# A change to a kernel

A Trainium2 kernel in raw Bass. Each change is traced through the code before it is run; then its result is given, and at the end why.

## The inputs

From the reference program:

~~~python
D_MODEL = 1024
BATCH = 1
SEQ = 256
DEPTH = 1
HEAD_DIM = 64
MOBA_HEADS = 8
DSA_HEADS = 8
N_HEADS = MOBA_HEADS + DSA_HEADS
MIX_WIDTH = N_HEADS * HEAD_DIM
MOBA_WIDTH = MOBA_HEADS * HEAD_DIM
DSA_WIDTH = DSA_HEADS * HEAD_DIM
MOBA_BLOCK = 256
MOBA_TOPK = 3
IDX_HEADS = 4
IDX_DIM = 64
DSA_TOPK_MAX = 256
N_BUCKETS = 32
MAX_DISTANCE = 4096
PEER_HEADS = 8
PEER_NKEYS = 128
PEER_EXPERTS = PEER_NKEYS * PEER_NKEYS
PEER_DKEY = 256
PEER_TOPK = 16
Q_CHUNK = 128
T_CHUNK = 128
EPS = 1e-6
PROJ_SIZES = (MOBA_WIDTH, MOBA_WIDTH, MOBA_WIDTH, DSA_WIDTH, DSA_WIDTH, DSA_WIDTH,
              IDX_HEADS * IDX_DIM, IDX_DIM, IDX_HEADS)
PROJ_WIDTH = 3 * MOBA_WIDTH + 3 * DSA_WIDTH + IDX_HEADS * IDX_DIM + IDX_DIM + IDX_HEADS
DEPTH_2 = 2
N_MIXERS = 2
ROPE_THETA = 10000.0
NORM_EPS = 1e-6
Q_BLOCK = 128
NSA_Q_HEADS = D_MODEL // HEAD_DIM
NSA_KV_HEADS = 4
NSA_GROUP = NSA_Q_HEADS // NSA_KV_HEADS
CMP_BLOCK = 32
CMP_STRIDE = 16
CMP_HIDDEN = 4 * HEAD_DIM
SEL_BLOCK = 64
def setup_inputs(seed=0):
    out = dict(first_inputs(seed))
    for name, value in second_inputs(seed + 1).items():
        if name != "x":
            out[name + "_2"] = value
    return out
def setup_inputs(seed=0):
    import zlib
    import numpy as np
    out = dict(_drawn_inputs(seed))
    spreads = {}
    factors = {'norm_attn': 7.068,
     'norm_ffn': 6.368,
     'norm_final': 7.559,
     'nsa_phi_b1_2': 44.17,
     'nsa_phi_b2_2': 41.144,
     'swa_sinks_2': 12.721,
     'ada_b_2': 3.611,
     'norm_g_2': 2.931,
     'nsa_cmp_pe_2': 4.271}
    for name, (base, spread) in spreads.items():
        noise = np.random.default_rng([zlib.crc32(name.encode()), seed]).standard_normal(out[name].shape)
        drawn = base * np.exp(spread * noise) if base else spread * noise
        out[name] = __import__('jax').numpy.asarray(drawn.astype(out[name].dtype))
    for name, factor in factors.items():
        out[name] = (out[name] * factor).astype(out[name].dtype)
    return out
~~~

## The kernel

This version passes the check below. Parts that the changes do not touch are left out, as marked.

~~~python
from contextlib import ExitStack
import numpy as np
import concourse.bass as bass
from concourse import mybir
F32 = mybir.dt.float32
F32R = mybir.dt.float32r
BF16 = mybir.dt.bfloat16
I32 = mybir.dt.int32
U32 = mybir.dt.uint32
ALU = mybir.AluOpType
ACT = mybir.ActivationFunctionType
AX = mybir.AxisListType.X
P = 128
D = 1024
DB = D // P
T = 256
TT = T // P
# ... lines 18 to 25 left out
HIGHS = 4
LEAD = 4
PEER_HEADS, NKEYS, TOPK = 8, 128, 16
# ... lines 29 to 42 left out
FIRST_CHUNK = {}
CHUNKS = 0
for _name, _n in STREAM:
    FIRST_CHUNK[_name] = CHUNKS
    CHUNKS += _n
LAST_OF_Y = [FIRST_CHUNK["out1"] + 7, FIRST_CHUNK["v"] + NKEYS - 1, FIRST_CHUNK["out2"] + 7, FIRST_CHUNK["mlp2"] + 63,
             FIRST_CHUNK["out3"] + 7, FIRST_CHUNK["mlp3"] + 63]
# ... lines 50 to 57 stand in the diff
SH1, SC1, G1, SH2, SC2, G2 = range(6)
ADA_VECS = 18
# ... lines 60 to 92 left out
    first = [16, 23, 32, 46, 64, 91, 128, 182]
# ... lines 94 to 100 left out
A_XN = 0
# ... lines 102 to 141 left out
A_RAW = 5120
# ... lines 143 to 152 left out
A_TURN = 18944
# ... lines 154 to 164 left out
A_SINK = 27624
A_NF = 27648
# ... lines 167 to 172 stand in the diff
A_ACC3 = {15: A_WIN, 16: A_WIN + D, 14: A_WIN + 2 * D, 17: A_WIN + 3 * D}
ADA_ORDER = [*range(5), 12, 13, 5, *A_ACC2, 15, 16, 14, 17]
ADA_ROWS = {0: A_Y, 1: A_ACC + 5 * D, 4: 6 * D}
ADA_BEFORE = dict(start=0, qk1=DB, mixer1=2 * DB, out1=3 * DB, wq=4 * DB, peer=6 * DB, layer2=7 * DB, mlp2=13 * DB)
def two_blocks(nc, a):
    ctx = ExitStack()
    with ctx:
        def sb(name, shape, dt=F32):
            return ctx.enter_context(nc.sbuf_tensor(name, shape, dt))
# ... lines 182 to 185 left out
        S = Sem()
# ... lines 187 to 201 left out
        HT = at("ht", "ht", [P, DB, T])
        HTL = at("ht_low", "ht", [P, DB, T], F32R)
        HTH = at("ht_high", "hth", [P, DB, T], F32R)
# ... lines 205 to 209 left out
        X = sb("X", [P, TT, D])
# ... lines 211 to 214 left out
        small = sb("small", [P, 80])
# ... lines 216 to 221 left out
        gate = sb("gate", [P, 4, DB])
        iw = sb("iw", [P, 2, 4])
        negmax = sb("negmax", [P, 2, 4])
        sums = sb("sums", [P, 2, 4])
# ... lines 226 to 231 stand in the diff
        pickT = sb("pickT", [P, 4, T])
        banks = ctx.enter_context(nc.psum_tensor("banks", [P, 8, 512], F32))
        bias_rows = nc.dram_tensor("bias_rows", (16, ROW_COLS), F32, kind="Internal")
        ident = const[:, C_IDENT:C_IDENT + P]
# ... lines 236 to 253 left out
        XN = A(A_XN, TT, D)
        ZN = A(A_Y2, TT, D)
        XN2 = A(A_HIDDEN, TT, D)
# ... lines 257 to 268 left out
        def y_wait(engine, n, t, hf):
            if t and hf:
                engine.wait_ge(S["chunk_used"], LAST_OF_Y[n] + 1)
# ... lines 272 to 278 left out
        def xt(n, b):
            return banks[:, xt_bank(n, b), (b % 2) * T:(b % 2 + 1) * T]
        SUM_BANK = {0: 5, 1: 5, 2: 7, 3: 5, 4: 5, 5: 7, 6: 3, 7: 6, 8: 7, 9: 7, 10: 6}
# ... lines 282 to 295 left out
        PR = A(A_P, 2, 4, T)
# ... lines 297 to 305 left out
        GA = arena[:, :].rearrange("p (j t) -> p j t", j=NKEYS)
        ROPE_POS, ROPE_ANG, ROPE_RND, COS, SIN = (onehot[:].rearrange("p s w q c -> p (s w q c)")[:, i * T:(i + 1) * T] for i in range(5))
        Q2 = A(A_Q, DB, T)
        RAW = A(A_RAW, 3, T)
        KD = A(A_KD, 8, T)
        KC, VC = A(A_KC, 2, T), A(A_VC, 2, T)
# ... lines 312 to 314 left out
        TURN = A(A_TURN, T)
# ... lines 316 to 318 left out
        PACKED = A(A_P, 2, 4, T)[:, :, 0, 0:P]
# ... lines 320 to 323 left out
        WIKH, WIKL = narrow[:, 0], narrow[:, 1]
        NARROW_T = A(A_SCORE, T)
        WGH, WGL = narrow[:, 0, :, 0:48], narrow[:, 1, :, 0:48]
        RELU = A(A_RELU, 2, T)
# ... lines 328 to 350 left out
        chunk = FIRST_CHUNK
        OUTS = {}
        n_out = 0
        for name, n in [("qk1", 18), ("wq", 16), ("u", NKEYS), ("nsa", 16), ("up2", 32), ("swa", 10), ("up3", 32)]:
# ... lines 355 to 360 stand in the diff
            sp.dma_start(cvec[:], a["cvec"]).then_inc(S["c_loaded"], 16)
            sp.dma_start(X[:], a["x"].rearrange("a (t p) d -> p (a t) d", p=P)).then_inc(S["x_loaded"], 16)
            def load_chunk(c, more=0):
                s = c % SLOTS
                sp.wait_ge(S["chunk_used"], more + (c - SLOTS + 1))
                src = a["stream"][c] if isinstance(more, int) else a["stream"][bass.ds(more + c, 1)].rearrange("o p n -> (o p) n")
                sp.dma_start(ring[:, s, :], src).then_inc(S[f"slot{s}"], 16)
            def load_ada(i, slots, used, chunk_of_ada, landed, more=0):
                if used is not None:
                    sp.wait_ge(S["ada_used"], more + used)
                src = a["ada"][chunk_of_ada] if isinstance(more, int) else \
                    a["ada"][bass.ds(more + chunk_of_ada, 1)].rearrange("o p n -> (o p) n")
                sp.dma_start(A(slots[i % 2], D), src).then_inc(S[f"{landed}{i % 2}"], 16)
            for c in range(2 * DB):
# ... lines 375 to 378 left out
                sp.dma_start(A(ADA_START[c % STARTS], D), a["ada"][k if kind == "row" else DB + k]).then_inc(S[f"ada1_slot{c % STARTS}"], 16)
# ... lines 380 to 395 left out
            def load_ada_att1(k):
                slot = k % len(ADA_ATT1)
                sp.dma_start(A(ADA_ATT1[slot], D), a["ada"][3 * DB + k]).then_inc(S[f"ada_att1_slot{slot}"], 16)
# ... lines 399 to 483 left out
            for t in range(TT):
                for hf in range(2):
                    sp.wait_ge(S["x_ready"], x_group(6, t, hf))
                    sp.dma_start(a["out"][0, t * P:(t + 1) * P, cols[hf]], X[:, t, cols[hf]]).then_inc(S["stored"], 16)
            sp.wait_ge(S["stored"], 16 * 2 * TT)
        @block.gpsimd
        def _(pool):
            def low(c, more=0):
                pool.wait_ge(S["high_ready"], more + (NTH_SPLIT[c] + 1))
                pool.tensor_tensor(WL[:, c % SLOTS, :], ring[:, c % SLOTS, :], WH[:, c % HIGHS, :], ALU.subtract)\
                    .then_inc(S["low_by_pool"], 1)
            def lows(lo, hi):
                rounds = (hi - lo) // SLOTS
                if rounds:
                    with pool.Fori(0, rounds) as r:
                        for s in range(SLOTS):
                            low(lo + s, r * SLOTS)
# ... lines 501 to 518 stand in the diff
                pe.wait_ge(S[f"slot{c % SLOTS}"], 16 * (c // SLOTS + 1))
            def arrived_split(c, more=0):
                if c in NTH_BY_DVE:
                    pe.wait_ge(S["low_by_dve"], more + (NTH_BY_DVE[c] + 1))
                else:
                    pe.wait_ge(S["low_by_pool"], more + (NTH_BY_POOL[c] + 1))
                return WH[:, c % HIGHS, :], WL[:, c % SLOTS, :]
            def passes(out, w, x, start, stop, **kw):
                (wh, wl), (xh, xl) = w, x
                pe.matmul(out, wh, xh, start=start, stop=False, **kw)
                pe.matmul(out, wh, xl, start=False, stop=False, **kw)
# ... lines 530 to 540 stand in the diff
                m.then_inc(S["chunk_used"], 1)
# ... lines 542 to 555 stand in the diff
                return HTH[:, k, tile[t]], HTL[:, k, tile[t]]
            def norm_transpose(n, between=lambda: None):
                for t in range(TT):
                    if t:
# ... lines 560 to 574 stand in the diff
            def ada_columns(accs, call):
                n = len(accs)
# ... lines 577 to 596 left out
            def ada_turned(n, call):
                pe.wait_ge(S["ada_rows_taken"], ROW_CALLS.index(call) + 1)
# ... lines 599 to 601 left out
            def deep(name, chunks, cols, per=1, ready=None, y=None, rows_after=(), bank=0):
                lead = LEAD if y is not None else 0
                for c in range(chunks - lead):
# ... lines 605 to 613 left out
                    m.then_inc(S["chunk_used"], 1)
# ... lines 615 to 636 left out
            def scores(s, keys, queries):
# ... lines 638 to 647 left out
                outs = [banks[:, 2 * (n % 2) + j % 2, (j // 2) * T:(j // 2) * T + w] for j in range(4)]
# ... lines 649 to 727 left out
            def bias_by_distance():
# ... lines 729 to 731 left out
                pe.wait_ge(S["const_loaded"], 16)
# ... lines 733 to 747 left out
            pe.wait_ge(S["ada_used"], ADA_BEFORE["qk1"])
            for b in range(DB):
                m = pe.matmul(banks[:, 5, 2 * b + 1:2 * b + 2], ACC1[:, 1, b * P:(b + 1) * P], ones[:, 0:1], start=True, stop=True)
            m.then_inc(S["ada_summed"], 1)
# ... lines 752 to 761 stand in the diff
            for t in range(TT):
                m = pe.transpose(banks[:, 5, t * P:t * P + 68], NARROW_T[0:68, tile[t]], ident[0:68, 0:68])
# ... lines 764 to 771 left out
            pe.wait_ge(S["out_taken"], OUTS["qk1"] + 18)
# ... lines 773 to 790 left out
            deep("out1", 8, D, ready=lambda k: y_ready(0, k), y=0, rows_after=[(0, 2)])
            def summed_1():
                pe.wait_ge(S["ada_used"], ADA_BEFORE["wq"])
# ... lines 794 to 805 stand in the diff
                    if t == 0 and hp % 8 == 0:
                        arrived(chunk["subkeys"] + hp // 8)
# ... lines 808 to 812 left out
                    if t == 1 and hp % 8 == 7:
                        m.then_inc(S["chunk_used"], 1)
                    elif hp % 4 == 3:
                        m.then_inc(S["sk_ready"], 1)
            u0, o0 = chunk["u"], OUTS["u"]
# ... lines 818 to 873 left out
            for t in range(TT):
                for j in range(NKEYS - LEAD, NKEYS):
# ... lines 876 to 878 left out
                    if t:
                        m.then_inc(S["chunk_used"], 1)
            def rope(units, u0, raw0, more):
                for i, (raw, kind, par) in enumerate(units):
                    u = u0 + i
                    pe.wait_ge(S["out_taken"], raw0 + raw + 1)
# ... lines 885 to 897 left out
            def roped_product(name, n, units, u0, norm, beside={}):
                by = {}
                for i, u in enumerate(units):
                    by.setdefault(u[0], []).append((i, u))
                def between(m):
                    for i, u in by.get(m - 1, []):
# ... lines 904 to 917 stand in the diff
                                   columns_of(w, hf * 512, 512), first, last)
                        if last and not (t and hf):
                            m.then_inc(S["y_part"], 1)
                    return m
                def down(c, j, first=False, more=0):
                    w = arrived_split(c, more * 2)
                    pe.wait_ge(S["hidden_ready"], more + (h0 + j + 1))
# ... lines 925 to 939 stand in the diff
                        w = arrived_split(c0 + 32 + j)
                        pe.wait_ge(S["hidden_ready"], h0 + j + 1)
                        m = down_tile(w, j, t, False, j == 31)
                        if t:
                            m.then_inc(S["chunk_used"], 1)
# ... lines 945 to 965 left out
            pe.wait_ge(S["out_taken"], OUTS["nsa"] + 16)
            deep("nsa_v", 4, 512, per=2, bank=6)
            def phi_hidden():
# ... lines 969 to 971 left out
                for q in range(4):
# ... lines 973 to 975 left out
                    for l in range(4):
                        for kv in range(2):
# ... lines 978 to 980 left out
                            if l == 3:
                                m.then_inc(S["chunk_used"], 1)
# ... lines 983 to 1018 left out
            deep("out2", 8, D, ready=lambda k: y_ready(8, k), y=2, rows_after=[(2, 2), (3, 3)])
            def summed_3(used, vecs, call):
                pe.wait_ge(S["ada_used"], used)
# ... lines 1022 to 1031 stand in the diff
                    m = pe.transpose(banks[:, 4, t * P:(t + 1) * P], TURN[:, tile[t]], ident)
                m.then_inc(S["values_turned"], 1)
            roped_product("swa", 10, ROPES3, ROPE2, 4, beside={2: turn_values})
            pe.wait_ge(S["vv_taken"], 3)
            attention(att3, lambda s, h: KD[:, h // 8, :], lambda s, h: Q2[:, h // 2, :],
                      lambda s, h, kt: VV[:, kt, (h // 8) * HD:(h // 8 + 1) * HD])
# ... lines 1038 to 1044 stand in the diff
            def square_sum(n, t):
                if n:
                    act.wait_ge(S["x_ready"], x_group(n - 1, t, 1))
                src = ZN[:, t, :] if n == 3 else X[:, t, :]
# ... lines 1049 to 1053 left out
                act.activation(small[:, 16 + 2 * n + t:17 + 2 * n + t], small[:, 2 * n + t:2 * n + t + 1], ACT.Sqrt,
                               scale=1.0 / D, bias=small[:, 14 + t:15 + t] if n == 3 else epsc[:]).then_inc(S["rms_ready"], 1)
            def x_squares(n, t):
                junk = XN[:, t, :] if n == 1 else SQUARES
                part, at = 72 + 2 * (n % 2) + t, 2 * n + t
                for hf in range(2):
                    act.wait_ge(S["x_ready"], x_group([0, 3, 4, 5][HALVED.index(n)], t, hf))
# ... lines 1061 to 1064 left out
                act.wait_ge(S["x_bias"], 2 * HALVED.index(n) + t + 1)
                act.activation(small[:, 16 + at:17 + at], small[:, at:at + 1], ACT.Sqrt,
                               scale=1.0 / D, bias=small[:, part + 4:part + 5]).then_inc(S["rms_ready"], 1)
            def y_squares(k, t):
                at = 2 * (k % 2) + t
                part, rest, bias, rms = (small[:, i + at:i + at + 1] for i in (48, 64, 68, 52))
# ... lines 1071 to 1073 left out
                act.activation(bias, part, ACT.Identity, scale=1.0 / D, bias=epsc[:]).then_inc(S["y_bias"], 1)
                y_wait(act, 2 + k, t, 1)
                act.activation(SQUARES[:, cols[1]], y_part(t, 1), ACT.Square, accum_out=rest).then_inc(S["y_sums"], 1)
                act.wait_ge(S["y_sums"], 4 * k + 2 * t + 2)
                act.wait_ge(S["y_bias"], 2 * k + t + 1)
                act.activation(rms, rest, ACT.Sqrt, scale=1.0 / D, bias=bias).then_inc(S["y_rms"], 1)
            def take_ada(n, call):
                act.wait_ge(S["ada_rows_ready"], ROW_CALLS.index(call) + 1)
# ... lines 1082 to 1086 left out
            def high(c, more=None):
                slot, n = f"slot{c % SLOTS}", 16 * (c // SLOTS + 1)
                act.wait_ge(S[slot], n if more is None else more * 16 + n)
                act.activation(WH[:, c % HIGHS, :], ring[:, c % SLOTS, :], ACT.Copy).then_inc(S["high_ready"], 1)
            def used(c, more=None, between=lambda: None):
                act.wait_ge(S["chunk_used"], c + 1 if more is None else more * SLOTS + (c + 1))
                between()
                if c + HIGHS in NTH_SPLIT:
                    high(c + HIGHS, more)
            def scaled(n):
# ... lines 1097 to 1117 stand in the diff
                act.wait_ge(S["negmax_ready"], n + 1)
                if n >= 2:
                    act.wait_ge(S["probs_transposed"], n - 1)
                for j in range(4):
                    bank, col = (j // 2, j % 2) if s["kind"] == "cmp" else (j % 2, j // 2)
                    dst = PACKED[:, n % 2, 32 * j:32 * j + w] if s["kind"] == "cmp" else PR[:, n % 2, j, 0:w]
# ... lines 1124 to 1130 left out
            def take_probs(s):
# ... lines 1132 to 1136 left out
                if s["kind"] == "cmp":
                    act.activation(PT[:, n % 2, 0, 0, :], banks[:, 4, 0:P], ACT.Copy).then_inc(S["pt_taken"], 1)
                else:
                    act.activation(PT[:, n % 2, :, 0:kts, :],
                                   banks[:, 4:6, :].rearrange("p b (j k c) -> p (b j) k c", j=2, k=2)[:, :, 0:kts, :],
                                   ACT.Copy).then_inc(S["pt_taken"], 1)
# ... lines 1143 to 1205 left out
            outs = banks[:, 4:6, :].rearrange("p a b -> p (a b)")[:, T:T + 4 * P]
            act.activation(outs, outs, ACT.Relu).then_inc(S["index_taken"], 1)
            act.wait_ge(S["index_ready"], 2)
            outs = banks[:, 6:8, :].rearrange("p a b -> p (a b)")
# ... lines 1210 to 1247 left out
            def experts(first, last):
                c0, o0 = chunk["u"], OUTS["u"]
# ... lines 1250 to 1301 left out
            def gated_high(j, more=0):
                src = GA[:, j, :] if isinstance(more, int) else GA[:, bass.ds(more + j, 1), :].rearrange("p o t -> p (o t)")
                act.activation(gated(j)[:, 0, :], src, ACT.Copy).then_inc(S["ga_high_ready"], 1)
# ... lines 1305 to 1307 left out
            act.wait_ge(S["out_taken"], OUTS["u"] + NKEYS)
# ... lines 1309 to 1336 left out
            for m in range(16):
                used(chunk["nsa"] + m)
                o = OUTS["nsa"] + m
                if m in (2, 3):
                    dst, scale = VC[:, m - 2, :], 1.0
                else:
# ... lines 1343 to 1349 stand in the diff
                if m == 5:
                    act.wait_ge(S["rope_done"], 2)
                    for kv, src in ((0, KC), (1, VC)):
                        if kv:
                            act.wait_ge(S["out_taken"], OUTS["nsa"] + 4)
# ... lines 1355 to 1363 left out
            for t in range(TT):
                act.activation(VV[:, t, :], banks[:, 6 + t, :], ACT.Copy).then_inc(S["vv_taken"], 1)
# ... lines 1366 to 1370 left out
            def beside_att2(i):
                if i == 2:
# ... lines 1373 to 1377 left out
                    for j in range(4):
                        rows = slice(32 * j, 32 * j + N_CMP)
                        act.activation(VCC[rows, :, j // 2, (j % 2) * HD:(j % 2 + 1) * HD],
                                       banks[rows, 7, T:2 * T].rearrange("p (g c) -> p g c", g=4), ACT.Copy).then_inc(S["cmp_taken"], 1)
                if i >= len(att2) - HIGHS:
                    used(chunk["phi"] + 8 + i - len(att2))
# ... lines 1384 to 1406 stand in the diff
                x_squares(4 + k, 0)
                used(first + 1)
# ... lines 1409 to 1420 left out
            for m in range(10):
                used(chunk["swa"] + m)
# ... lines 1423 to 1429 stand in the diff
                    act.activation(VV[:, :, 0:P], banks[:, 4, 0:T].rearrange("p (t c) -> p t c", t=2), ACT.Copy)\
                        .then_inc(S["vv_taken"], 1)
# ... lines 1432 to 1439 left out
        def _(dve):
# ... lines 1441 to 1459 left out
            def ada_piece(i, used, landed, slots, acc, layer, more=0, landed_more=0):
                dve.wait_ge(S[f"{landed}{i % 2}"], landed_more + 16 * (i // 2 + 1))
                dve.wait_ge(S["ada_used"], more + used)
# ... lines 1463 to 1471 left out
            def scale_column(n, norm_row):
                layer, kind = divmod(n, 2)
                v = 6 * layer + (SC2 if kind else SC1)
                dve.scalar_tensor_tensor(out=scl[:, n, :], in0=mod[:, v, :], scalar=1.0, in1=norms[:, norm_row, :],
                                         op0=ALU.add, op1=ALU.mult).then_inc(S["scl_ready"], 1)
            def normalise(k, t):
                dve.wait_ge(S["rms_ready"], rms_count(k, t))
# ... lines 1479 to 1487 stand in the diff
                dve.tensor_scalar(small[:, part + 4:part + 5], small[:, part:part + 1], 1.0 / D, EPS, ALU.mult, ALU.add)\
                    .then_inc(S["x_bias"], 1)
            def low(c, more=0):
                dve.wait_ge(S["high_ready"], more + (NTH_SPLIT[c] + 1))
                dve.tensor_tensor(WL[:, c % SLOTS, :], ring[:, c % SLOTS, :], WH[:, c % HIGHS, :], ALU.subtract)\
                    .then_inc(S["low_by_dve"], 1)
            def shift_banks(n):
# ... lines 1495 to 1513 stand in the diff
            def maxima(s):
                n, w = s["n"], width(s)
                dve.wait_ge(S["scores_ready"], n + 1)
                order = "p a (h c) -> p a h c" if s["kind"] == "cmp" else "p a (h c) -> p h a c"
                src = banks[:, 2 * (n % 2):2 * (n % 2) + 2, :].rearrange(order, h=2)[:, :, :, 0:w]
                if s["kind"] != "swa":
                    dve.tensor_reduce(negmax[:, n % 2, :], src, AX, ALU.max, negate=True).then_inc(S["negmax_ready"], 1)
# ... lines 1521 to 1523 left out
                dve.scalar_tensor_tensor(out=negmax[:, n % 2, :], in0=sink, scalar=-1.0, in1=negmax[:, n % 2, :],
                                         op0=ALU.mult, op1=ALU.min).then_inc(S["negmax_ready"], 1)
# ... lines 1526 to 1544 left out
            def y_low(s):
                dve.wait_ge(S["y_high_ready"], s["unit"] + 1)
                y = slice(2 * s["g"], 2 * s["g"] + 2), tile[s["t"]]
                dve.tensor_tensor(HTL[:, y[0], y[1]], banks[:, 6 + s["unit"] % 2, 0:T].rearrange("p (j c) -> p j c", j=2),
                                  HTH[:, y[0], y[1]], ALU.subtract).then_inc(S["y_low_ready"], 1)
# ... lines 1550 to 1570 left out
            link(dve.reciprocal(ctmp[:], ctmp[:]))
            dve.tensor_tensor(csilu[:], cvec[:], ctmp[:], ALU.mult).then_inc(S["csilu_ready"], 1)
# ... lines 1573 to 1578 stand in the diff
                    dve.wait_ge(S["rows_ready"], 1)
                    dve.tensor_tensor(A(A_R, ROW_COLS)[0:16, :], banks[0:16, 4, 0:ROW_COLS],
# ... lines 1581 to 1594 left out
            dve.tensor_copy(ident_b[:], ident).then_inc(S["bf16_ready"], 1)
# ... lines 1596 to 1603 left out
            for t in range(TT):
                src = banks[:, 5, t * P:t * P + 64]
# ... lines 1606 to 1612 left out
            for t in range(TT):
# ... lines 1614 to 1624 left out
                dve.tensor_scalar(sel_b[:, t, 0:w], sc, PICKED / 2, NEG, ALU.is_gt, ALU.mult).then_inc(S["sel_ready"], 1)
# ... lines 1626 to 1640 left out
            def residual1(k, t):
                dve.wait_ge(S["gate_rows_taken"], k + 1)
                for hf in range(2):
                    y_wait(dve, k, t, hf)
                    dve.tensor_tensor(y_part(t, hf), y_part(t, hf), gate_rows(k)[:, cols[hf]], ALU.mult).then_inc(S["y_gated1"], 1)
                for hf in range(2):
                    dve.wait_ge(S["y_gated1"], 4 * k + 2 * t + hf + 1)
                    dve.tensor_tensor(X[:, t, cols[hf]], y_part(t, hf), X[:, t, cols[hf]], ALU.add).then_inc(S["x_ready"], 1)
# ... lines 1649 to 1652 left out
            for t in range(TT):
                residual1(0, t)
                x_bias(1, t)
                if t == 0:
                    low(chunk["wq"])
# ... lines 1658 to 1667 stand in the diff
                dve.wait_ge(S["ada_used"], ADA_BEFORE["wq"] + k)
                add_ada(k % DB, A(ADA_WQ[slot], D), A(A_ACC_WQ[k // DB], D), 1)
# ... lines 1670 to 1684 left out
            for t in range(TT):
# ... lines 1686 to 1698 left out
                dve.tensor_tensor(tops[t], tops[t], posf, ALU.subtract).then_inc(S["top_shifted"], 1)
# ... lines 1700 to 1712 left out
            for i in range(3):
                for t in range(TT):
                    src = (tops[t] if i == 2 else picks[t][i]).rearrange("p a b -> p (a b)")
# ... lines 1716 to 1739 left out
                dve.tensor_tensor(g, banks[:, 6 + o % 2, 0:T], g, ALU.mult).then_inc(S["out_taken"], 1)
# ... lines 1741 to 1768 left out
            def gated_low(j, more=0):
                src = GA[:, j, :] if isinstance(more, int) else GA[:, bass.ds(more + j, 1), :].rearrange("p o t -> p (o t)")
# ... lines 1771 to 1841 left out
            def rope(units, u0, dst, only=None):
                for i, (raw, kind, par) in enumerate(units):
# ... lines 1844 to 1851 left out
                    dve.tensor_tensor(t1, x, COS, ALU.mult)
                    link(dve.tensor_tensor(t2, banks[:, u % 4, T:2 * T], SIN, ALU.mult))
# ... lines 1854 to 1860 stand in the diff
                dve.tensor_scalar(X[:, t, :], ZN[:, t, :], small[:, 32 + t:33 + t], None, ALU.mult)
            mod_columns([11], 6)
# ... lines 1863 to 1880 left out
            dve.tensor_scalar(GATE[:, 0, 0:48:3], GATE[:, 0, 0:48:3], valid[:, 0:1], None, ALU.mult).then_inc(S["gates2_ready"], 1)
# ... lines 1882 to 1891 left out
            def residual2(k, t):
# ... lines 1893 to 1901 left out
                for hf in range(2):
                    dve.wait_ge(S["y_gated"], 4 * k + 2 * t + hf + 1)
                    dve.scalar_tensor_tensor(out=X[:, t, cols[hf]], in0=(XN if k else XN2)[:, t, cols[hf]], scalar=r, in1=X[:, t, cols[hf]],
                                             op0=ALU.mult, op1=ALU.add).then_inc(S["x_ready"], 1)
            def branch_end(k, first):
                for t in range(TT):
                    residual2(k, t)
                    x_bias(4 + k, t)
                    if t == 0:
                        low(first)
                    norm(4 + k, t)
# ... lines 1913 to 1922 stand in the diff
                ada_piece(i, ADA_BEFORE["mlp2"] + i, "ada_mlp", ADA_LAYER3, acc, 1,
                          0 if r is None else r * DB, 0 if r is None else r * (16 * DB // 2))
            def hidden(name):
                c0, o0, base = chunk["mlp" + name], OUTS["up" + name], 32 * (int(name) - 2)
                def ada(j, r=None):
                    if name == "2":
                        ada_mlp(j + 4, r)
                def one(j, more=0):
                    s = j % 2
                    dve.wait_ge(S["out_taken"], more + (o0 + j + 1))
                    done = more + (base + j + 1)
                    dve.tensor_tensor(RELU[:, s, :], RELU[:, s, :], RELU[:, s, :], ALU.mult).then_inc(S["relu_squared"], 1)
                    dve.wait_ge(S["relu_squared"], done)
                    dve.tensor_copy(HIDH[:, j % HIDS, :], RELU[:, s, :]).then_inc(S["hidden_high"], 1)
# ... lines 1937 to 1957 stand in the diff
            dve.wait_ge(S["ada_summed"], 8)
            dve.tensor_tensor(mod[:, 8, :], banks[:, SUM_BANK[7], T:T + DB], ada_b[:, 8, :], ALU.add).then_inc(S["mod_ready"], 1)
# ... lines 1960 to 1984 left out
def kernel(**inputs):
# ... lines 1986 to 1988 left out
    def blocks(m):
        k, n = m.shape
        return m.reshape(k // D, DB, P, n // P, P).transpose(3, 0, 2, 1, 4).reshape(-1, P, D)
    def columns(m, *ranges):
# ... lines 1993 to 1999 stand in the diff
    stream = np.concatenate([
        blocks(columns(wi, (0, 1024), (1536, 2560), (3072, 3328))),
        columns(wi, (1024, 1536), (2560, 3072)).reshape(DB, P, D),
# ... lines 2003 to 2016 left out
    ada = np.concatenate([m.reshape(DB, P, 6, D).transpose(2, 0, 1, 3).reshape(48, P, D)
                          for m in (w["w_ada"][0], w["ada_w_2"][0], w["ada_w_2"][1])])
    ada = ada.reshape(ADA_VECS, DB, P, D)[ADA_ORDER].reshape(-1, P, D)
# ... lines 2020 to 2042 left out
~~~

## The check

Each version is built for the chip and then run in the instruction-level simulator with its race detector on. The run must end, and the outputs must be finite and agree with the reference within bounds. A version can fail by a data race, a semaphore race, a deadlock, NaN or inf, wrong values, a read of memory that it has not written, or a refusal by the build. The simulator fills memory that was never written with NaN and refuses most reads of bytes that still belong to an earlier tile.

## Change 1, to the kernel above

~~~diff
--- before.py
+++ after.py
@@ -50,8 +50,9 @@
 WHOLE = [FIRST_CHUNK[name] + i for name in ("subkeys", "phi") for i in range(dict(STREAM)[name])]
 SPLIT = [c for c in range(CHUNKS) if c not in WHOLE]
 NTH_SPLIT = {c: i for i, c in enumerate(SPLIT)}
-BY_DVE = [FIRST_CHUNK[name] + i for name, first, n in [("qk1", 0, 2), ("wq", 0, 16), ("v", HIGHS, NKEYS + 2), ("out2", 0, HIGHS), ("mlp2", 0, 64 + 2),
-                                                    ("mlp3", 0, 64)] for i in range(first, n)]
+BY_DVE = [FIRST_CHUNK[name] + i for name, first, n in [("qk1", 0, 2), ("wq", 0, 1), ("wq", 3, 16), ("v", HIGHS, NKEYS + 1), ("out2", 0, HIGHS),
+                                                    ("mlp2", 0, 1), ("mlp2", 3, 64 + 1), ("mlp3", 0, 1), ("mlp3", 3, 64)]
+          for i in range(first, n)]
 BY_POOL = [c for c in SPLIT if c not in BY_DVE]
 NTH_BY_DVE = {c: i for i, c in enumerate(BY_DVE)}
 NTH_BY_POOL = {c: i for i, c in enumerate(BY_POOL)}
@@ -167,6 +168,9 @@
 A_HIDDEN = 8192
 A_HIDDEN_LOW = 9216
 HIDS = 4
+BLOCK_ORDER = [0, 2, 1, 3, 4, 5, 6, 7]
+DVE_BLOCKS = [0, 1]
+ACT_BLOCKS = [b for b in range(DB) if b not in DVE_BLOCKS]
 A_RELU = 16384
 ADA_LAYER3 = [A_NF + D, A_NF + 2 * D]
 A_ACC2 = {v: i * D for i, v in enumerate([8, 9, 10, 6, 7, 11])}
@@ -226,6 +230,7 @@
         rsum = sb("rsum", [P, 2, 4])
         dsink = sb("dsink", [P, 2, 4])
         epsc = sb("epsc", [P, 1])
+        rdiag = sb("rdiag", [P, TT, P])
         ones_row = sb("ones_row", [1, 60])
         one_of = sb("one_of", [P, 12])
         valid = sb("valid", [P, 4])
@@ -355,6 +360,9 @@
             OUTS[name] = n_out
             n_out += n
         ROPE2, ROPE3 = len(ROPES2), len(ROPES3)
+        PAIRED = [OUTS[name] for name in ("wq", "nsa", "up2", "swa", "up3")]
+        def out_home(n):
+            return banks[:, 2 if n in PAIRED else 6 + n % 2, 0:T]
         block = ctx.enter_context(nc.Block())
         @block.sync
         def _(sp):
@@ -501,18 +509,23 @@
                 for c in range(lo + rounds * SLOTS, hi):
                     low(c)
             def split_done(n):
-                pool.wait_ge(S["ht_by_dve"], 12 * (n + 1))
+                pool.wait_ge(S["ht_low"], DB * (n + 1))
             pool.wait_ge(S["low_by_dve"], 2)
             lows(2, chunk["wq"])
+            lows(chunk["wq"] + 1, chunk["wq"] + 3)
             split_done(1)
             lows(chunk["u"], chunk["v"])
             lows(chunk["v"], chunk["v"] + HIGHS)
+            low(chunk["nsa"] + 1)
             split_done(2)
             lows(chunk["nsa"] + 2, chunk["phi"])
             pool.memset(A(A_VCC, D + 4 * 2 * N_CMP), 0.0).then_inc(S["cmp_zeroed"], 1)
             lows(chunk["out2"] + HIGHS, chunk["mlp2"])
+            lows(chunk["mlp2"] + 1, chunk["mlp2"] + 3)
+            low(chunk["swa"] + 1)
             split_done(4)
             lows(chunk["swa"] + 2, chunk["mlp3"])
+            lows(chunk["mlp3"] + 1, chunk["mlp3"] + 3)
         @block.tensor
         def _(pe):
             def arrived(c):
@@ -530,11 +543,9 @@
                 return pe.matmul(out, wl, xh, start=False, stop=stop, **kw)
             def columns_of(w, lo, n):
                 return w[0][:, lo:lo + n], w[1][:, lo:lo + n]
-            def chunk_blocks(c, out, rhs, more=0, ready=None, middle=None):
+            def chunk_blocks(c, out, rhs, more=0, middle=None):
                 w = arrived_split(c, more)
                 for k in range(DB):
-                    if ready:
-                        ready(k)
                     if middle and k == DB // 2:
                         middle()
                     m = passes(out, columns_of(w, k * P, P), rhs(k), k == 0, k == DB - 1)
@@ -542,14 +553,29 @@
             def out_bank(n, more=None):
                 if more is None:
                     if n >= 2:
-                        pe.wait_ge(S["out_taken"], n - 1)
+                        pe.wait_ge(S["out_taken"], n - 2 if n - 2 in PAIRED else n - 1)
                 else:
                     pe.wait_ge(S["out_taken"], more + (n - 1))
-                return banks[:, 6 + n % 2, 0:T]
-            def product(name, n, rhs, ready, between=lambda m: None):
-                for m in range(n):
-                    chunk_blocks(chunk[name] + m, out_bank(OUTS[name] + m), rhs, ready=None if m else ready)
-                    between(m)
+                return out_home(n)
+            def first_pair(c, o, norm):
+                ws = [arrived_split(c + i) for i in range(2)]
+                outs = [out_bank(o + i) for i in range(2)]
+                for i, k in enumerate(BLOCK_ORDER):
+                    wait_high(norm, k)
+                    for (wh, wl), out in zip(ws, outs):
+                        pe.matmul(out, wh[:, k * P:(k + 1) * P], HTH[:, k, :], start=i == 0, stop=False)
+                        pe.matmul(out, wl[:, k * P:(k + 1) * P], HTH[:, k, :], start=False, stop=False)
+                    pe.wait_ge(S["ht_low"], DB * norm + i + 1)
+                    for (wh, wl), out in zip(ws, outs):
+                        m = pe.matmul(out, wh[:, k * P:(k + 1) * P], HTL[:, k, :], start=False, stop=i == DB - 1)
+                        if i == DB - 1:
+                            m.then_inc(S["chunk_used"], 1)
+            def product(name, n, rhs, norm, between=lambda m: None):
+                first_pair(chunk[name], OUTS[name], norm)
+                for m in range(2, n):
+                    chunk_blocks(chunk[name] + m, out_bank(OUTS[name] + m), rhs)
+                    for i in range(m + 1) if m == 2 else [m]:
+                        between(i)
             def h_rhs(k):
                 return HTH[:, k, :], HTL[:, k, :]
             def h_tile(k, t):
@@ -560,15 +586,17 @@
                         between()
                     pe.wait_ge(S["xn_ready"], TT * n + t + 1)
                     for b in range(DB):
-                        m = pe.transpose(xt(n, b)[:, tile[t]],
-                                         (XN2 if n in (2, 3) else XN)[:, t, b * P:(b + 1) * P], ident)
+                        m = pe.matmul(xt(n, b)[:, tile[t]], (ZN if n == 2 else X)[:, t, b * P:(b + 1) * P], rdiag[:, t, :],
+                                      start=True, stop=True)
                         if t == TT - 1 and b % 2:
                             m.then_inc(S["xt_ready"], 1)
             def y_ready(units, k):
                 pe.wait_ge(S["y_low_ready"], units + 2 * (k // 2) + 2)
-            def h_ready(n, k):
-                pe.wait_ge(S["hth_by_act"], 6 * n + min(k + 1, 6))
-                pe.wait_ge(S["ht_by_dve"], 12 * n + 5 + k)
+            def wait_high(n, k):
+                if k in DVE_BLOCKS:
+                    pe.wait_ge(S["hth_by_dve"], 2 * n + DVE_BLOCKS.index(k) + 1)
+                else:
+                    pe.wait_ge(S["hth_by_act"], 6 * n + ACT_BLOCKS.index(k) + 1)
             def keep_busy(n, bank):
                 for _ in range(n):
                     pe.matmul(banks[:, bank, :], ident_b[:], const[:, 0:T].bitcast(BF16), start=True, stop=True)
@@ -752,10 +780,11 @@
             pe.wait_ge(S["rows_taken"], 1)
             w = arrived_split(chunk["qk1"])
             out = out_bank(OUTS["qk1"])
-            for k in range(DB):
-                h_ready(0, k)
-                passes(out, columns_of(w, k * P, P), h_rhs(k), k == 0, k == DB - 1)
-                m = passes(banks[0:68, 4, 0:T], (WIKH[:, k, :], WIKL[:, k, :]), h_rhs(k), k == 0, k == DB - 1)
+            for i, k in enumerate(BLOCK_ORDER):
+                wait_high(0, k)
+                pe.wait_ge(S["ht_low"], i + 1)
+                passes(out, columns_of(w, k * P, P), h_rhs(k), i == 0, i == DB - 1)
+                m = passes(banks[0:68, 4, 0:T], (WIKH[:, k, :], WIKL[:, k, :]), h_rhs(k), i == 0, i == DB - 1)
             m.then_inc(S["chunk_used"], 1)
             chunk_blocks(chunk["qk1"] + 1, out_bank(OUTS["qk1"] + 1), h_rhs)
             pe.wait_ge(S["narrow_taken"], 1)
@@ -794,12 +823,12 @@
                 ada_columns([ACC1[:, v, :] for v in range(3, 5)], 2)
             pe.wait_ge(S["gate_rows_taken"], 1)
             norm_transpose(1, summed_1)
-            keep_busy(6, 13 - SUM_BANK[2])
+            keep_busy(2, 13 - SUM_BANK[2])
             def summed_wq(m):
                 if m == 13:
                     pe.wait_ge(S["ada_used"], ADA_BEFORE["peer"])
                     ada_columns([A(first, D) for first in A_ACC_WQ], 3)
-            product("wq", 16, h_rhs, lambda k: h_ready(1, k), summed_wq)
+            product("wq", 16, h_rhs, 1, summed_wq)
             pe.wait_ge(S["out_taken"], OUTS["wq"] + 16)
             for t in range(TT):
                 for hp in range(16):
@@ -904,14 +933,14 @@
                         rope([u], u0 + i, OUTS[name], 0)
                     if m in beside:
                         beside[m]()
-                product(name, n, h_rhs, lambda k: h_ready(norm, k), between)
+                product(name, n, h_rhs, norm, between)
                 for m in (n - 1,):
                     for i, u in by.get(m, []):
                         rope([u], u0 + i, OUTS[name], 0)
             def mlp(name, norm):
                 c0, o0, h0 = chunk["mlp" + name], OUTS["up" + name], 32 * (int(name) - 2)
-                def up(c, n, more=None, ready=None):
-                    chunk_blocks(c, out_bank(n, more), h_rhs, more=0 if more is None else more * 2, ready=ready)
+                def up(c, n, more=None):
+                    chunk_blocks(c, out_bank(n, more), h_rhs, more=0 if more is None else more * 2)
                 def down_tile(w, j, t, first, last):
                     for hf in range(2):
                         m = passes(y_part(t, hf), (HIDH[:, j % HIDS, tile[t]], HIDL[:, j % HIDS, tile[t]]),
@@ -925,15 +954,15 @@
                     for t in range(TT):
                         m = down_tile(w, j, t, first, False)
                     m.then_inc(S["chunk_used"], 1)
-                up(c0, o0, ready=lambda k: h_ready(norm, k))
+                first_pair(c0, o0, norm)
                 for j in range(4):
-                    up(c0 + 1 + 2 * j, o0 + 1 + j)
-                    down(c0 + 2 + 2 * j, j, first=j == 0)
+                    up(c0 + 2 + 2 * j, o0 + 2 + j)
+                    down(c0 + 3 + 2 * j, j, first=j == 0)
                 with pe.Fori(0, 6) as r:
                     for j in range(4, 8):
-                        up(c0 + 1 + 2 * j, o0 + 1 + j, more=r * 4)
-                        down(c0 + 2 + 2 * j, j, more=r * 4)
-                for j in range(29, 32):
+                        up(c0 + 2 + 2 * j, o0 + 2 + j, more=r * 4)
+                        down(c0 + 3 + 2 * j, j, more=r * 4)
+                for j in range(30, 32):
                     up(c0 + 28 + j, o0 + j)
                 for t in range(TT):
                     for j in range(32 - LEAD, 32):
@@ -1022,10 +1051,10 @@
                 ada_columns([A(A_ACC3[v], D) for v in vecs], call)
             pe.wait_ge(S["gate_rows_taken"], 4)
             norm_transpose(3, lambda: ada_columns([A(A_ACC2[v], D) for v in (9, 10)], 8))
-            keep_busy(6, 13 - SUM_BANK[8])
+            keep_busy(2, 13 - SUM_BANK[8])
             mlp("2", 3)
             norm_transpose(4, lambda: summed_3(ADA_BEFORE["mlp2"] + 4 * DB, (14, 17), 9))
-            keep_busy(6, 13 - SUM_BANK[9])
+            keep_busy(2, 13 - SUM_BANK[9])
             def turn_values():
                 pe.wait_ge(S["out_taken"], OUTS["swa"] + 2)
                 for t in range(TT):
@@ -1038,7 +1067,7 @@
             deep("out3", 8, D, ready=lambda k: y_ready(16, k), y=4, rows_after=[(4, 2), (5, 3)])
             pe.wait_ge(S["gate_rows_taken"], 6)
             norm_transpose(5, lambda: summed_3(ADA_BEFORE["mlp2"] + 4 * DB, (15, 16), 10))
-            keep_busy(6, 13 - SUM_BANK[10])
+            keep_busy(2, 13 - SUM_BANK[10])
             mlp("3", 5)
         @block.scalar
         def _(act):
@@ -1097,21 +1126,21 @@
                 layer, kind = divmod(n, 2)
                 act.wait_ge(S["scl_ready"], n + 1)
                 v = 6 * layer + (SH2 if kind else SH1)
-                def take_high(b):
-                    act.wait_ge(S["ht_by_act"], 6 * n + b + 1)
+                def take_high(i):
+                    b = ACT_BLOCKS[i]
+                    act.wait_ge(S["ht_by_act"], 6 * n + i + 1)
                     act.activation(HTH[:, b, :], HT[:, b, :], ACT.Copy).then_inc(S["hth_by_act"], 1)
-                for b in range(6):
+                for i, b in enumerate(ACT_BLOCKS):
                     act.wait_ge(S["xt_ready"], DB // 2 * n + b // 2 + 1)
                     act.activation(HT[:, b, :], xt(n, b), ACT.Identity,
                                    scale=scl[:, n, b:b + 1], bias=mod[:, v, b:b + 1]).then_inc(S["ht_by_act"], 1)
-                    if b:
-                        take_high(b - 1)
+                    if i:
+                        take_high(i - 1)
                 take_high(5)
             def take(name, n, dst, func=ACT.Copy, scale=lambda m: 1.0, between=lambda m: None):
                 for m in range(n):
                     used(chunk[name] + m)
-                    o = OUTS[name] + m
-                    act.activation(dst(m), banks[:, 6 + o % 2, 0:T], func, scale=scale(m)).then_inc(S["out_taken"], 1)
+                    act.activation(dst(m), out_home(OUTS[name] + m), func, scale=scale(m)).then_inc(S["out_taken"], 1)
                     between(m)
             def exps(s):
                 n, w = s["n"], width(s)
@@ -1343,7 +1372,7 @@
                     dst, scale = RAW[:, m % 3, :], 0.125 if 4 <= m < 12 else 1.0
                     if m >= 3 and m - 3 in last_unit:
                         act.wait_ge(S["rope_done"], last_unit[m - 3] + 1)
-                act.activation(dst, banks[:, 6 + o % 2, 0:T], ACT.Copy, scale=scale).then_inc(S["out_taken"], 1)
+                act.activation(dst, out_home(o), ACT.Copy, scale=scale).then_inc(S["out_taken"], 1)
                 if m == 14:
                     act.wait_ge(S["gate_products"], 1)
                     act.activation(TURN[0:48, :], banks[0:48, 4, 0:T], ACT.Copy).then_inc(S["gate_turning"], 1)
@@ -1384,23 +1413,24 @@
             attention(att2, take_hidden, beside_att2)
             def hidden(name):
                 c0, o0, base = chunk["mlp" + name], OUTS["up" + name], 32 * (int(name) - 2)
-                def take_relu(c, j, more=None):
-                    used(c, more)
+                def relu(j, more=None):
                     if more is not None:
                         act.wait_ge(S["hidden_ready"], more * 4 + (base + j - 1))
                     elif j >= 2:
                         act.wait_ge(S["hidden_ready"], base + j - 1)
-                    act.activation(RELU[:, j % 2, :], banks[:, 6 + (o0 + j) % 2, 0:T], ACT.Relu).then_inc(S["out_taken"], 1)
-                take_relu(c0, 0)
+                    act.activation(RELU[:, j % 2, :], out_home(o0 + j) if j < 2 else banks[:, 6 + (o0 + j) % 2, 0:T], ACT.Relu)\
+                        .then_inc(S["out_taken"], 1)
+                for j in range(2):
+                    used(c0 + j, None, lambda: relu(j))
                 for j in range(4):
-                    take_relu(c0 + 1 + 2 * j, j + 1)
-                    used(c0 + 2 + 2 * j)
+                    used(c0 + 2 + 2 * j, None, lambda: relu(j + 2))
+                    used(c0 + 3 + 2 * j)
                 with act.Fori(1, 7) as r:
                     for j in range(4):
-                        take_relu(c0 + 1 + 2 * j, j + 1, r)
-                        used(c0 + 2 + 2 * j, r)
-                for j in range(29, 32):
-                    take_relu(c0 + 28 + j, j)
+                        used(c0 + 2 + 2 * j, r, lambda: relu(j + 2, r))
+                        used(c0 + 3 + 2 * j, r)
+                for j in range(30, 32):
+                    used(c0 + 28 + j, None, lambda: relu(j))
             def branch_end(k, first):
                 y_squares(k, 0)
                 used(first)
@@ -1423,7 +1453,7 @@
                 o = OUTS["swa"] + m
                 if m >= 3 and m - 3 in last_unit:
                     act.wait_ge(S["rope_done"], last_unit[m - 3] + 1)
-                act.activation(TURN if m == 1 else RAW[:, m % 3, :], banks[:, 6 + o % 2, 0:T], ACT.Copy, scale=0.125 if m > 1 else 1.0)\
+                act.activation(TURN if m == 1 else RAW[:, m % 3, :], out_home(o), ACT.Copy, scale=0.125 if m > 1 else 1.0)\
                     .then_inc(S["out_taken"], 1)
                 if m == 3:
                     act.wait_ge(S["values_turned"], 1)
@@ -1479,9 +1509,7 @@
                 link(dve.reciprocal(small[:, 32 + t:33 + t], small[:, 16 + 2 * k + t:17 + 2 * k + t]))
             def norm(k, t):
                 normalise(k, t)
-                dst, src = XN2 if k in (3, 4) else XN, ZN if k == 3 else X
-                dve.tensor_scalar(dst[:, t, :], src[:, t, :], small[:, 32 + t:33 + t], None, ALU.mult)\
-                    .then_inc(S["xn_ready"], 1)
+                dve.tensor_scalar(rdiag[:, t, :], ident, small[:, 32 + t:33 + t], None, ALU.mult).then_inc(S["xn_ready"], 1)
             def x_bias(n, t):
                 part = 72 + 2 * (n % 2) + t
                 dve.wait_ge(S["act_sums"], SQUARED[n] + 2 * t + 1)
@@ -1495,19 +1523,29 @@
                 layer, kind = divmod(n, 2)
                 v = 6 * layer + (SH2 if kind else SH1)
                 dve.wait_ge(S["scl_ready"], n + 1)
-                for b in (6, 7):
+                def block(b):
                     dve.wait_ge(S["xt_ready"], DB // 2 * n + b // 2 + 1)
                     dve.tensor_scalar(HT[:, b, :], xt(n, b), scl[:, n, b:b + 1],
                                       mod[:, v, b:b + 1], ALU.mult, ALU.add).then_inc(S["ht_by_dve"], 1)
-                for b in (6, 7):
-                    dve.wait_ge(S["ht_by_dve"], 12 * n + b - 5)
-                    dve.tensor_copy(HTH[:, b, :], HT[:, b, :]).then_inc(S["ht_by_dve"], 1)
-                for b in range(DB):
-                    if b < 6:
-                        dve.wait_ge(S["hth_by_act"], 6 * n + b + 1)
+                def high(b):
+                    i = 2 * n + DVE_BLOCKS.index(b) + 1
+                    dve.wait_ge(S["ht_by_dve"], i)
+                    dve.tensor_copy(HTH[:, b, :], HT[:, b, :]).then_inc(S["hth_by_dve"], 1)
+                def rest(b):
+                    if b in DVE_BLOCKS:
+                        dve.wait_ge(S["hth_by_dve"], 2 * n + DVE_BLOCKS.index(b) + 1)
                     else:
-                        dve.wait_ge(S["ht_by_dve"], 12 * n + 4)
-                    dve.tensor_tensor(HTL[:, b, :], HT[:, b, :], HTH[:, b, :], ALU.subtract).then_inc(S["ht_by_dve"], 1)
+                        dve.wait_ge(S["hth_by_act"], 6 * n + ACT_BLOCKS.index(b) + 1)
+                    dve.tensor_tensor(HTL[:, b, :], HT[:, b, :], HTH[:, b, :], ALU.subtract).then_inc(S["ht_low"], 1)
+                block(0)
+                high(0)
+                rest(0)
+                block(1)
+                rest(2)
+                high(1)
+                rest(1)
+                for b in range(3, DB):
+                    rest(b)
             def split_narrow(w, wh, wl):
                 link(dve.tensor_copy(wh, w))
                 dve.tensor_tensor(wl, w, wh, ALU.subtract).then_inc(S["narrow_split"], 1)
@@ -1573,6 +1611,7 @@
             dve.wait_ge(S["csilu_ready"], 1)
             for k in range(DB):
                 if k == 2:
+                    dve.wait_ge(S["const_loaded"], 16)
                     for t in range(TT):
                         norm(0, t)
                 if k == 5:
@@ -1658,10 +1697,9 @@
                 norm(1, t)
             mod_columns([3, 4], 2)
             scale_column(1, 1)
-            low(chunk["wq"] + 1)
             shift_banks(1)
             for k in range(2 * DB):
-                if k + 2 < 16:
+                if 0 < k < 14:
                     low(chunk["wq"] + k + 2)
                 slot = k % len(ADA_WQ)
                 dve.wait_ge(S[f"ada_wq_slot{slot}"], 16 * (k // len(ADA_WQ) + 1))
@@ -1854,7 +1892,6 @@
                     dve.tensor_tensor(dst(i), t1, t2, ALU.add).then_inc(S["rope_done"], 1)
             mod_columns([6, 7], 5)
             scale_column(2, branch_row(2))
-            low(chunk["nsa"] + 1)
             shift_banks(2)
             for t in range(TT):
                 normalise(2, t)
@@ -1913,10 +1950,9 @@
                 mod_columns([[9, 10], [14, 17], [15, 16]][k], 8 + k)
                 if k != 1:
                     scale_column([3, None, 5][k], branch_row([3, None, 5][k]))
-                low(first + 1)
                 shift_banks(3 + k)
                 if k != 1:
-                    low(first + 2)
+                    low(first + 3)
             def ada_mlp(i, r=None):
                 first = A_ACC3[15] + i // DB * D
                 acc = A(first, D) if r is None else arena[:, bass.ds(r * D + first, D)]
@@ -1937,21 +1973,26 @@
                     dve.wait_ge(S["hidden_high"], done)
                     dve.tensor_tensor(HIDL[:, j % HIDS, :], RELU[:, s, :], HIDH[:, j % HIDS, :], ALU.subtract)\
                         .then_inc(S["hidden_ready"], 1)
-                for j in range(4):
+                for j in range(2):
                     one(j)
+                    low(c0 + j + 4)
+                    ada(j)
+                for j in range(2, 4):
+                    one(j)
+                    low(c0 + 2 * j + 2)
                     low(c0 + 2 * j + 3)
-                    low(c0 + 2 * j + 4)
                     ada(j)
                 with dve.Fori(0, 3) as r:
                     for j in range(4, 12):
                         one(j, r * 8)
+                        low(c0 + 2 * j + 2, r * 16)
                         low(c0 + 2 * j + 3, r * 16)
-                        low(c0 + 2 * j + 4, r * 16)
                         ada(j, r)
-                one(28)
-                low(c0 + 59)
-                low(c0 + 60)
-                for j in range(29, 32):
+                for j in (28, 29):
+                    one(j)
+                    low(c0 + 2 * j + 2)
+                    low(c0 + 2 * j + 3)
+                for j in (30, 31):
                     one(j)
                     low(c0 + 32 + j)
             low(chunk["out2"] + 2)
@@ -1993,7 +2034,7 @@
         return np.concatenate([m[:, lo:hi] for lo, hi in ranges], axis=1)
     def up_and_down(up, down):
         ups, downs = blocks(up), down.reshape(-1, P, D)
-        return np.concatenate([ups[:1], np.stack([ups[1:29], downs[:28]], axis=1).reshape(-1, P, D), ups[29:], downs[28:]])
+        return np.concatenate([ups[:2], np.stack([ups[2:30], downs[:28]], axis=1).reshape(-1, P, D), ups[30:], downs[28:]])
     def by_partition(m, *shape):
         return np.ascontiguousarray(np.moveaxis(m.reshape(*shape, P), -1, 0))
     wi, ni, si = w["w_in"][0], w["nsa_w_in_2"][0], w["swa_w_in_2"][0]
~~~

### Trace

1. Inventory, hunk by hunk.
- BY_DVE/BY_POOL: wq+1,2, mlp2+1,2, mlp3+1,2, nsa+1 and swa+1 move to the pool. These counts drive `low_by_dve` and `low_by_pool`.
- New BLOCK_ORDER, DVE_BLOCKS, ACT_BLOCKS.
- New `rdiag` [P,2,P] fp32, 1 KiB per partition.
- PAIRED and `out_home`: the first output of wq, nsa, up2, swa, up3 goes to bank 2.
- Pool: `split_done` on `ht_low`, extra lows.
- PE: `first_pair`, `out_bank`, `product`, `norm_transpose` as matmul, `wait_high`, qk1 order, `keep_busy(2)`, mlp order.
- ACT: `scaled` on blocks 2..7, takes through `out_home`, reordered hidden loop.
- DVE: `norm` writes `rdiag`, `shift_banks` takes blocks 0,1, a `const_loaded` wait, moved lows, new hidden schedule.
- Host: `up_and_down` order.

2. Split counts. DVE wants wq 0,3..15. It issues `low(chunk["wq"])`, then k=1..13 gives wq+3..wq+15. The pool issues wq+1, wq+2 after `lows(2, chunk["wq"])`, in chunk order. BY_DVE's v range ends at v+128 = nsa+0 and its mlp2 range ends at mlp2+64 = swa+0. The pool issues v+0..3, nsa+1, nsa+2.. and mlp2+1,2, swa+1, swa+2.., mlp3+1,2. Both match the NTH numbering.

3. mlp lows on DVE. `low(first)` and `low(first + 3)` cover 0 and 3. Then j=0 gives 4, j=1 gives 5, j=2 gives 6,7, j=3 gives 8,9. In the loop, j=4,r=0 gives 10,11; j=4,r=1 gives 26,27; j=11,r=2 gives 56,57. Then 28 gives 58,59, 29 gives 60,61, and 30, 31 give 62, 63. Complete and ascending.

4. Stream order. The host emits ups 0,1, then 28 pairs (ups 2..29, downs 0..27), chunks 2..57, then ups 30,31 (58,59), then downs 28..31 (60..63). PE: the pair takes 0,1; `up(c0 + 2 + 2*j, o0 + 2 + j)` and `down(c0 + 3 + 2*j, j)` run j=0..3 and 24 times in the loop; `up(c0 + 28 + j)` gives 58,59; the tail reads `c0 + 32 + j` = 60..63. ACT's last loop trip r=6, j=3 reaches c0+8+48=56 and 57, then 58, 59. The orders agree.

5. Can mlp deadlock? `one(j)` needs output j, which is chunk 2j-2 for j = 2..30. Its `low(c0+2j+2)` needs `high`, issued by ACT at `used(c0+2j-2)`; `low(c0+2j+3)` needs chunk 2j-1, which is down(j-2) and needs hidden j-2. All are earlier. PE's chunk 2j needs a low issued after `one(j-1)`, whose own input is chunk 2j-4. For j=2: low 6 after chunk 2, low 7 after chunk 3 = down(0), which needs only `one(0)`. No cycle.

6. Does HIDH, four deep, get overwritten early? Output j, up to j = 30, is now issued after down(j-3) and before down(j-2); output 31 follows down(27) too. `one(j)` replaces slot j-4, whose down finished before output j, since the Trainium skill (TensorE page) says matmuls complete in program order. At j=30, output 30 follows down(27), and slot 26 is free. RELU is two deep: ACT waits `hidden_ready` base+j-1 for j>=2, and its loop form with `more*4` gives the same value. Closed.

7. `out_bank` waits. The offsets are wq 18, u 34, nsa 162, up2 178, swa 210, up3 220, all even, so a first output would have had bank 6. Now output o is in bank 2, o+1 in bank 7, o+2 in bank 6. For o+1 the wait is `out_taken` >= o, which does not include o itself, so issuing both together cannot block. For o+2, n-2 is in PAIRED and the wait is o; bank 6's earlier output is o-2, covered. For o+3 the wait is o+2, so o+1 has left bank 7. Readers use `out_home` too; ACT's loop form only has j>=2.

8. Is bank 2 free? In mlp, whatever bank `y_part` has, the first `down` waits `hidden_ready` >= h0+1, reached only after ACT's Relu read output 0. `rope` on PE waits `out_taken` >= raw0+raw+1 >= raw0+1, so an `u % 4 == 2` unit follows the read of bank 2. Residual reads of y banks on DVE come before the `xn_ready` that PE waits for. The `xt_bank` body is left out, so whether bank 2 holds an xt block for these norms cannot be read. The transpose of t=0 runs while y of t=1 is pending, which argues against the t=1 y banks; y's own placement is also unseen.

9. Bank 7 is written earlier than before. SUM_BANK for calls 2, 5, 8 and 9 is 7, read by `mod_columns`. `first_pair` waits `wait_high(norm, 0)`, that is `hth_by_dve` 2n+1, incremented in `shift_banks`, which follows `mod_columns` and the `scl_ready` wait that depends on it where a scale is formed. Call 9 (vectors 14,17) has no scale in that branch end, but mod results are used behind waits of the same engine; DVE is strict FIFO and `high(0)` waits on `block(0)`'s completion. For call 10 the bank is 6, and `keep_busy` uses 7.

10. `shift_banks` counts. `ht_by_dve` becomes 2n+1 (block 0), 2n+2 (block 1); `high(b)` waits exactly these. `ht_low` rises in the order 0,2,1,3..7, which is BLOCK_ORDER, so DB*norm+i+1 names the right block. `rest(2)` waits `hth_by_act` 6n+1, ACT's first. HT and HTL share bytes: is HT destroyed before HTH is taken? `rest` waits on the high copy of the same block in both branches. Blocks 0,1 share one xt bank and DVE alone reads it; ACT reads the other pairs.

11. `norm_transpose`. out = X_block.T @ diag(r), giving X[t,d]*r[t]: the same values as scaling then transposing. Operands are fp32 SBUF, output 128 columns of fp32 PSUM, legal. ZN for n=2 corresponds to norm k=3, whose source was ZN. X/ZN completion reaches PE through `x_ready`, ACT's squares, `rms_ready`, DVE, `xn_ready`.

12. WAR on `rdiag`, X, ZN. `rest(7)` waits `hth_by_act` 6n+6; ACT's block 7 waited `xt_ready` 4n+4, incremented by the final matmul. Later DVE writes of `rdiag` and X are therefore ordered. ZN is still read by DVE after `shift_banks(2)` for the X product, so its overwriting comes later.

13. `ident` on DVE at k==2: `const_loaded` is waited for. Could that DMA sit behind an ada wait? PE's `bias_by_distance` waits it, so it must arrive early; whether it arrives without ada use at k=2..4 lies in left-out lines.

14. `product`: between(0), (1), (2) run after chunk 2. ACT's first wait on `rope_done` is for m>=3, and rope of raw 0 is issued in between(1), before chunk 3. swa `turn_values` in between(2) waits o+2, then ACT's m==3 waits `values_turned`. No cycle. qk1: bank 4 and bank 6 groups start at i==0 and stop at i==7, and both wait high and low.

15. `first_pair` matmuls: wh·xh, wl·xh, wh·xl in two different banks, start only on the first of each, `chunk_used` twice at the end in order. The accumulation rule of the Trainium skill (PSUM page) is kept.

16. Weighing. No fault closed on a printed line. Riskiest new access is output o in bank 2; it is closed for later writers by `hidden_ready` and `out_taken`, with the xt placement unseen. Next is the `const_loaded` wait. Forecast: the version passes.

Verdict before the run: it passes the check (chance of passing: 80 in 100).

### Result

The version passed the check.

## Why change 1 passed

A near version failed with a data race:

~~~text
PsumBankConflict: PSUM bank conflict (core 0): DVE READ(banks) and the earlier Activation READ(banks) both use PSUM bank 0, partitions 0-31, and nothing orders them: the earlier instruction is Activation instruction #18 and engine DVE is only synchronized with Activation instructions through #15.
Prior Instruction I-7967 : ACT Activation wait:S[xt_ready]>=1 out=[dt.float32@ht_56_set+256:[[2048, 128], [1, 256]]] in=[dt.float32@banks_set+256:[[4096, 128], [1, 256]], dt.float32@mod_set+1:[[144, 128], [1, 1]], dt.float32@scl_set+1:[[48, 128], [1, 1]], 0] func=ActivationFunctionType.Identity  update:S[ht_by_act]++1
[cut]
~~~

From that version to this one:

~~~diff
--- before.py
+++ after.py
@@ -169,6 +169,6 @@
 A_HIDDEN_LOW = 9216
 HIDS = 4
-BLOCK_ORDER = [0, 1, 2, 3, 7, 4, 5, 6]
-DVE_BLOCKS = [0, 7]
+BLOCK_ORDER = [0, 2, 1, 3, 4, 5, 6, 7]
+DVE_BLOCKS = [0, 1]
 ACT_BLOCKS = [b for b in range(DB) if b not in DVE_BLOCKS]
 A_RELU = 16384
@@ -1541,11 +1541,9 @@
                 high(0)
                 rest(0)
-                block(7)
+                block(1)
+                rest(2)
+                high(1)
                 rest(1)
-                high(7)
-                rest(2)
-                rest(3)
-                rest(7)
-                for b in (4, 5, 6):
+                for b in range(3, DB):
                     rest(b)
             def split_narrow(w, wh, wl):
~~~

The place easiest to break is the split of a transposed pair. `xt` puts blocks b and b+1 of an even b in one bank (`(b % 2) * T`), and `xt_ready` rises once per pair, so both engines pass the same wait together.

The near version had `DVE_BLOCKS = [0, 7]`. ACT then read block 1, at `banks_set+256` in bank 0 after `wait:S[xt_ready]>=1`. The DVE read in the same bank is likely `block(0)`, since the message does not print that instruction. Nothing ordered the two reads. Blocks 6 and 7 were split the same way; no run shows that pair failing.

Here `DVE_BLOCKS = [0, 1]` gives DVE a whole pair, and `ACT_BLOCKS` becomes 2 to 7, three whole pairs. `block(1)` replaces `block(7)`, and the subtractions follow the new `BLOCK_ORDER`. The kernel before the change also kept pairs whole: ACT took `range(6)`, DVE took `(6, 7)`.

The rule is stated by the message, and by the Trainium skill's PSUM page: two engines on one bank and quadrant collide, reads against reads included. That page measured wrong data and error 1004 for a ScalarE read with a VectorE read, so the near version would be at risk on a chip (not run).

The trace in hindsight. Step 10 decided it: "Blocks 0,1 share one xt bank and DVE alone reads it; ACT reads the other pairs". It did not say that two readers in one bank already conflict, and step 16 ranked bank 2 as the riskiest access instead. The counts of steps 2 to 4, 7 and 10 recount correctly. The result settles, for the simulator, the open doubts of step 8 (bank 2 against the unseen body of `xt_bank`) and step 13 (the `const_loaded` wait). Both rested on left-out lines, and step 8's remark about a pending y was a guess. Step 2's `v+128 = nsa+0` and step 4's 48 also lean on unprinted constants.

To carry over. When a change redistributes PSUM blocks between ScalarE and VectorE, map each block to its bank and check that no bank is split between the two without a semaphore, even when both only read.
